# A change to a kernel

A Trainium2 kernel in Tile. Each change is traced through the code before it is run; then its result is given, and at the end why.

## The inputs

From the reference program:

~~~python
D_MODEL = 2048
BATCH = 1
SEQ = 512
DEPTH = 1
N_MEM = 256
EXPAND = 2
D_MIX = EXPAND * D_MODEL
N_GROUPS = 4
D_GROUP = D_MIX // N_GROUPS
CONV_WIDTH = 31
SHORT_CONV_WIDTH = 3
HYENA_ORDER = 2
HYENA_DIRS = 2
HYENA_BANDS = 16
HYENA_EMB = 1 + 2 * HYENA_BANDS
HYENA_FFN = 64
HYENA_FAST_DECAY = -math.log(1e-2) / 0.3
HYENA_SLOW_DECAY = -math.log(1e-2) / 1.5
MEM_HEADS = 4
MEM_HEAD_DIM = D_GROUP // MEM_HEADS
N_IN = 2 * D_GROUP + D_GROUP + (HYENA_ORDER + 1) * D_GROUP + D_GROUP + D_MIX
EPS = 1e-6
kernel_name = "hybrid_conv_fourier_hyena_memattn_encoder"
_drawn_inputs = setup_inputs
def setup_inputs(seed: int = 0) -> dict:
    key = jax.random.key(seed)
    ks = iter(jax.random.split(key, 40))
    f32 = jnp.float32
    def nrm(shape, scale):
        return scale * jax.random.normal(next(ks), shape, f32)
    def gain(shape):
        return 1.0 + nrm(shape, 0.05)
    G = D_GROUP
    decay_base = jnp.linspace(HYENA_SLOW_DECAY, HYENA_FAST_DECAY, G, dtype=f32)
    return {
        "x": nrm((BATCH, SEQ, D_MODEL), 1.0),
        "mem": nrm((BATCH, N_MEM, D_MODEL), 1.0),
        "positions": jnp.arange(SEQ, dtype=jnp.int32),
        "mem_norm_g": gain((D_MODEL,)),
        "pre_norm_g": gain((DEPTH, D_MODEL)),
        "post_norm_g": gain((DEPTH, D_MODEL)),
        "w_in": nrm((DEPTH, D_MODEL, N_IN), D_MODEL ** -0.5),
        "conv_dw_w": nrm((DEPTH, CONV_WIDTH, G), CONV_WIDTH ** -0.5),
        "conv_dw_b": nrm((DEPTH, G), 0.02),
        "conv_ln_g": gain((DEPTH, G)),
        "conv_ln_b": nrm((DEPTH, G), 0.02),
        "conv_pw_w": nrm((DEPTH, G, G), G ** -0.5),
        "conv_pw_b": nrm((DEPTH, G), 0.02),
        "fnet_w": nrm((DEPTH, G, G), G ** -0.5),
        "fnet_b": nrm((DEPTH, G), 0.02),
        "hy_short_w": nrm((DEPTH, SHORT_CONV_WIDTH, 3 * G), SHORT_CONV_WIDTH ** -0.5),
        "hy_short_b": nrm((DEPTH, 3 * G), 0.02),
        "hy_fw1": nrm((DEPTH, HYENA_EMB, HYENA_FFN), HYENA_EMB ** -0.5),
        "hy_fb1": nrm((DEPTH, HYENA_FFN), 0.1),
        "hy_freq1": gain((DEPTH, HYENA_FFN)),
        "hy_fw2": nrm((DEPTH, HYENA_FFN, HYENA_FFN), HYENA_FFN ** -0.5),
        "hy_fb2": nrm((DEPTH, HYENA_FFN), 0.1),
        "hy_freq2": gain((DEPTH, HYENA_FFN)),
        "hy_fw3": nrm((DEPTH, HYENA_FFN, HYENA_ORDER * HYENA_DIRS * G), HYENA_FFN ** -0.5),
        "hy_decay": decay_base * (1.0 + nrm((DEPTH, HYENA_ORDER, HYENA_DIRS, G), 0.1)),
        "hy_skip": nrm((DEPTH, HYENA_ORDER, G), 0.5),
        "mem_wk": nrm((DEPTH, D_MODEL, G), D_MODEL ** -0.5),
        "mem_wv": nrm((DEPTH, D_MODEL, G), D_MODEL ** -0.5),
        "group_norm_g": gain((DEPTH, D_MIX)),
        "w_out": nrm((DEPTH, D_MIX, D_MODEL), D_MIX ** -0.5),
    }
def setup_inputs(seed=0):
    import zlib
    import numpy as np
    out = dict(_drawn_inputs(seed))
    spreads = {}
    factors = {'conv_dw_b': 4.332,
     'conv_ln_g': 8.849,
     'conv_ln_b': 22.35,
     'conv_pw_b': 15.351,
     'fnet_b': 5.454,
     'hy_freq1': 3.427,
     'hy_freq2': 4.387,
     'hy_short_b': 3.517}
    for name, (base, spread) in spreads.items():
        noise = np.random.default_rng([zlib.crc32(name.encode()), seed]).standard_normal(out[name].shape)
        drawn = base * np.exp(spread * noise) if base else spread * noise
        out[name] = __import__('jax').numpy.asarray(drawn.astype(out[name].dtype))
    for name, factor in factors.items():
        out[name] = (out[name] * factor).astype(out[name].dtype)
    return out
~~~

## The kernel

This version passes the check below. Parts that the changes do not touch are left out, as marked.

~~~python
import math
from contextlib import ExitStack
import numpy as np
import concourse.bass as bass
import concourse.tile as tile
from concourse import mybir
from concourse.masks import make_identity
from concourse._compat import with_exitstack
F32 = mybir.dt.float32
F32R = mybir.dt.float32r
I32 = mybir.dt.int32
AF = mybir.ActivationFunctionType
ALU = mybir.AluOpType
AX = mybir.AxisListType
PSUM = bass.MemoryType.PSUM
DRAM = bass.MemoryType.DRAM
P = 128
L = 512
D = 2048
G = 1024
NM = 256
KD = D // P
CT = G // P
W31 = 31
PARS = (("small", 8), ("sh_b", 24), ("sh_w", 72), ("skip", 16), ("conv_b", 8), ("conv_w", 248), ("grp_g", 32), ("ln_g", 8), ("ln_b", 8), ("pw_b", 8), ("fn_b", 8))
NPAR = sum(n for _, n in PARS)
CONV1 = (0, 2, 4, 6)
EPS = 1e-6
MAGIC = 12582912.0
# ... lines 30 to 34 left out
def encoder_kernel(ctx: ExitStack, tc: tile.TileContext, a: dict, out: bass.AP):
    nc = tc.nc
    act, dve, pool, pe, sp = nc.scalar, nc.vector, nc.gpsimd, nc.tensor, nc.sync
    mul, add, sub = ALU.mult, ALU.add, ALU.subtract
    cst = ctx.enter_context(tc.tile_pool(name="cst", bufs=1))
    xgp = ctx.enter_context(tc.tile_pool(name="xgp", bufs=1))
    stg = ctx.enter_context(tc.tile_pool(name="stg", bufs=3))
    yp = ctx.enter_context(tc.tile_pool(name="yp", bufs=1))
    psf = ctx.enter_context(tc.tile_pool(name="psf", bufs=2, space=PSUM))
    psg = ctx.enter_context(tc.tile_pool(name="psg", bufs=6, space=PSUM))
    drm = ctx.enter_context(tc.tile_pool(name="drm", bufs=1, space=DRAM))
    kdm = drm.tile([P, CT, 256], F32, tag="kdm", name="kdm")
    vdm = drm.tile([P, 2, 1024], F32, tag="vdm", name="vdm")
    qdm = drm.tile([P, CT, 512], F32, tag="qdm", name="qdm")
    uid = [0]
    def nm(s):
        uid[0] += 1
        return f"{s}_{uid[0]}"
    def pf():
        return psf.tile([P, 512], F32, tag="pf", name=nm("pf"))
    def pg():
        return psg.tile([P, 512], F32, tag="pg", name=nm("pg"))
    def ytile(i, dt=F32):
        return yp.tile([P, 4, 512], dt, tag=f"y{i}", name=nm(f"y{i}"))
    def split(h, l, src, scale=None):
        if scale is None:
            act.activation(h, src, AF.Copy)
            dve.tensor_tensor(l, src, h, op=sub)
        else:
            act.activation(h, src, AF.Copy, scale=scale)
            dve.scalar_tensor_tensor(l, src, scale, h, op0=mul, op1=sub)
    def load(src, n=1024):
        raw = stg.tile([P, 1024], F32, tag="raw", name=nm("raw"))
        sp.dma_start(raw[:, :n], src)
        return raw
    def wsplit(src, n=512):
        h = stg.tile([P, 512], F32R, tag="wh", name=nm("wh"))
        l = stg.tile([P, 512], F32R, tag="wl", name=nm("wl"))
        split(h[:, :n], l[:, :n], src)
        return h, l
    def mm3(ps, wh, wl, xh, xl, start, stop):
        pe.matmul(ps, wh, xh, start=start, stop=False)
        pe.matmul(ps, wh, xl, start=False, stop=False)
        pe.matmul(ps, wl, xh, start=False, stop=stop)
    xts = [ytile(4 + i) for i in range(4)]
    norm_g = cst.tile([P, 2, KD], F32, tag="norm_g", name="norm_g")
    sp.dma_start(norm_g, a["norm_g"])
    mem_g, pre_g = norm_g[:, 0, :], norm_g[:, 1, :]
    par = cst.tile([P, NPAR], F32, tag="par", name="par")
    off = 0
    pv = {}
    for n_, w_ in PARS:
        pv[n_] = par[:, off:off + w_]
        off += w_
    conv_w = pv["conv_w"].rearrange("p (c t) -> p c t", c=CT)
    sh_w = pv["sh_w"].rearrange("p (c t) -> p c t", t=3)
    skip = pv["skip"].rearrange("p (o c) -> p o c", o=2)
    conv_b, ln_g, ln_b, pw_b, fn_b, sh_b, grp_g, small = (pv[n_] for n_ in ("conv_b", "ln_g", "ln_b", "pw_b", "fn_b", "sh_b", "grp_g", "small"))
    ident = cst.tile([P, P], F32, tag="ident", name="ident")
    make_identity(nc, ident)
    ones = cst.tile([P, P], F32, tag="ones", name="ones")
    dve.memset(ones, 1.0)
    epsc = cst.tile([P, 1], F32, tag="epsc", name="epsc")
    dve.memset(epsc, EPS)
    def rstd_of(pn, n, scale):
        r = cst.tile([P, 4], F32, tag="rstd", name=nm("rstd"), bufs=2)[:, 0:n]
        act.activation(r, pn, AF.Sqrt, bias=epsc, scale=scale)
        dve.reciprocal(r, r)
        return r
    def spread(dst, r, n, bank=None):
        pbc = (bank or pg)()
        for j in range(n):
            d = cst.tile([P, P], F32, tag="diag", name=nm("diag"), bufs=2)
# ... lines 108 to 110 left out
    def column_sums(pn, src, n, first, last):
        for j in range(n):
            pe.matmul(pn[:, j:j + 1], src[:, P * j:P * j + P], ones[:, 0:1], start=first and j == 0, stop=last and j == n - 1)
    hH = xgp.tile([P, KD, 512], F32R, tag="hH", name="hH")
    hL = xgp.tile([P, KD, 512], F32R, tag="hL", name="hL")
    h2s = cst.tile([P, 512], F32R, tag="rsg", name="h2s")
    w0 = ctx.enter_context(ExitStack())
    wp = w0.enter_context(tc.tile_pool(name="wx", bufs=2))
    def wt(tag, shape=(P, 512), dt=F32, bufs=2):
        return wp.tile(list(shape), dt, tag=tag, name=nm(tag), bufs=bufs)
# ... lines 121 to 124 left out
    cnt = [0]
    def mem_tile(k, stats):
        i = cnt[0] % 4
        cnt[0] += 1
        mt = ma[:, i // 2, 256 * (i % 2):256 * (i % 2) + 256]
        sp.dma_start(mt, a["memT"][:, k, :])
        mh, ml = mb[:, 2 * i, :], mb[:, 2 * i + 1, :]
        split(mh, ml, mt, mem_g[:, k:k + 1])
        if stats:
            if k == 0:
                act.activation(macc, mt, AF.Square)
            else:
                sq = wt("msq", (P, 256))
                act.activation(sq, mt, AF.Square)
                pool.tensor_tensor(macc, sq, macc, op=add)
        return mh, ml
    def mem_keys(k, mh, ml, raw):
        for hf in range(2):
            wh, wl = wsplit(raw[:, 512 * hf:512 * hf + 512])
            for m in range(4):
                s = slice(P * m, P * m + P)
                c = 4 * hf + m
                mm3(psk[c // 2][:, 256 * (c % 2):256 * (c % 2) + 256], wh[:, s], wl[:, s], mh, ml, k == 0 and c % 2 == 0, k == KD - 1 and c % 2 == 1)
    def mem_values(hf, mh, ml, raw, first, last):
        wh, wl = wsplit(raw)
        for m in range(2):
            s = slice(P * m, P * m + P)
            mm3(psv[hf][m], mh[:, s], ml[:, s], wh, wl, first, last)
    def mem_store(dst, ps, i):
        t = ma[:, 2 + i % 2, :]
        act.activation(t, ps, AF.Copy)
        sp.dma_start(dst, t)
# ... lines 157 to 177 left out
    negt = cst.tile([P, 4], F32, tag="negt", name="negt")
    def filter_net():
# ... lines 180 to 205 left out
        act.activation(h2t[64:], h2[64:], AF.Copy)
        dve.tensor_tensor(h2s[64:], h2[64:], h2t[64:], op=sub)
    psk = [pg() for _ in range(4)]
    psv = [[pg(), pg()], None]
    for k in range(8):
        mh, ml = mem_tile(k, True)
        raw = load(a["wk"][k])
        mem_keys(k, mh, ml, raw)
        raw = load(a["wv"][k][:, 0:512], 512)
        sp.dma_start(xts[k // 2][:, 2 * (k % 2):2 * (k % 2) + 2, :], a["xT"][:, 2 * k:2 * k + 2, :])
        mem_values(0, mh, ml, raw[:, 0:512], k == 0, False)
        if k == 1:
            filter_net()
        for i in range(2):
            x_ = xts[k // 2][:, 2 * (k % 2) + i, :]
            if k == 0 and i == 0:
                act.activation(xacc, x_, AF.Square)
            else:
                sq = wt("sq")
                act.activation(sq, x_, AF.Square)
                pool.tensor_tensor(xacc, sq, xacc, op=add)
    def project(b):
        ps = pf()
        for c in range(2):
            raw = load(a["w_std"][b, :, 1024 * c:1024 * c + 1024])
            for hf in range(2):
                wh, wl = wsplit(raw[:, 512 * hf:512 * hf + 512])
                for kk in range(4):
                    k = 8 * c + 4 * hf + kk
                    s = slice(P * kk, P * kk + P)
                    mm3(ps, wh[:, s], wl[:, s], hH[:, k, :], hL[:, k, :], k == 0, k == KD - 1)
        return ps
    cinv = cst.tile([P, 2, CT], F32, tag="cinv", name="cinv")
    kdr = [[drm.tile([P, 2, 4, 256], F32, tag=f"kd{cb}{o}", name=f"kd{cb}{o}") for o in range(2)] for cb in range(4)]
    pn = pf()
    column_sums(pn, xacc, 4, True, True)
    rs = wt("rs", bufs=1)
    spread(rs, rstd_of(pn[:, 0:4], 4, 1.0 / D), 4, pf)
    psv[1] = [pf(), pf()]
    for k in range(KD):
        hk = wt("hk")
        dve.scalar_tensor_tensor(hk, xts[k // 4][:, k % 4, :], pre_g[:, k:k + 1], rs, op0=mul, op1=mul)
        split(hH[:, k, :], hL[:, k, :], hk)
        if k % 2 == 0:
            kk = 8 + k // 2
            mh, ml = mem_tile(kk, True)
            raw = load(a["wk"][kk])
            mem_keys(kk, mh, ml, raw)
            raw = load(a["wv"][kk])
            for hf in range(2):
                mem_values(hf, mh, ml, raw[:, 512 * hf:512 * hf + 512], hf == 1 and kk == 8, hf == 0 and kk == KD - 1)
    for c in range(4):
        mem_store(kdm[:, 2 * c:2 * c + 2, :].rearrange("p a b -> p (a b)"), psk[c], c)
    for m in range(2):
        mem_store(vdm[:, m, 0:512], psv[0][m], m)
    rm = cst.tile([P, 2], F32, tag="rm", name="rm")
    pn = pg()
    column_sums(pn, macc, 2, True, True)
    dve.tensor_copy(rm, rstd_of(pn[:, 0:2], 2, 1.0 / D))
    for k in range(8):
        mh, ml = mem_tile(k, False)
        raw = load(a["wv"][k][:, 512:1024], 512)
        mem_values(1, mh, ml, raw[:, 0:512], False, k == 7)
    for m in range(2):
        mem_store(vdm[:, m, 512:1024], psv[1][m], m)
    w0.close()
    wv = ctx.enter_context(ExitStack())
    vxp = wv.enter_context(tc.tile_pool(name="vxp", bufs=1))
    w0 = ctx.enter_context(ExitStack())
    wp = w0.enter_context(tc.tile_pool(name="wp0", bufs=2))
    tabH = ytile(0, F32R).rearrange("p a b -> p (a b)")
    tabL = ytile(1, F32R).rearrange("p a b -> p (a b)")
    for i in range(2):
        raw = load(a["etab"][:, 1024 * i:1024 * i + 1024])
        for hf in range(2):
            s = slice(1024 * i + 512 * hf, 1024 * i + 512 * hf + 512)
            split(tabH[:, s], tabL[:, s], raw[:, 512 * hf:512 * hf + 512])
    n2 = cst.tile([P, 2, CT], F32, tag="n2", name="n2")
    pk = ytile(6)
    py = ytile(7)
    def filter_piece(cb, o, fh, fl, adec):
        abH = ytile(4 - 2 * o, F32R)
        abL = ytile(5 - 2 * o, F32R)
        acc = py[:, o, :]
        for jt in range(4):
            ps = pg()
            pe.matmul(ps, h2s[:, P * jt:P * jt + P], fh, start=True, stop=False)
            pe.matmul(ps, h2s[:, P * jt:P * jt + P], fl, start=False, stop=True)
            ex = wt("ex")
            act.activation(ex, adec, AF.Exp, scale=negt[:, jt:jt + 1])
            ft = wt("ft")
            dve.tensor_tensor(ft, ps, ex, op=mul)
            if jt == 0:
                dve.memset(ft[0:1, 256:512], 0.0)
            ab = wt("ab")
            dve.tensor_tensor(ab[:, :256], ft[:, :256], ft[:, 256:], op=add)
            dve.tensor_tensor(ab[:, 256:], ft[:, :256], ft[:, 256:], op=sub)
            if jt == 0:
                act.activation(acc, ft, AF.Square)
            else:
                sq = wt("fsq")
                act.activation(sq, ft, AF.Square)
                pool.tensor_tensor(acc, sq, acc, op=add)
            split(abH[:, jt, :], abL[:, jt, :], ab)
        for rt in range(2):
            pse, pso = pg(), pg()
            for par, pst in ((0, pse), (1, pso)):
                for cs in range(2):
                    for kt in range(2):
                        base = 1024 * cs + 512 * par + 256 * kt + P * rt
                        s = slice(base, base + P)
                        v = slice(256 * cs, 256 * cs + 256)
                        mm3(pst[:, v], tabH[:, s], tabL[:, s], abH[:, 2 * par + kt, v], abL[:, 2 * par + kt, v], kt == 0, kt == 1)
            sb = py[:, 2 + rt, :]
            act.activation(sb, pse, AF.Copy)
            kt_ = pk[:, 2 * rt:2 * rt + 2, :].rearrange("p a (c n) -> p (a c) n", c=2)
            sbv = sb.rearrange("p (c n) -> p c n", c=2)
            psv = pso.rearrange("p (c n) -> p c n", c=2)
            dve.tensor_tensor(kt_[:, 0::2, :], sbv, psv, op=add)
            dve.tensor_tensor(kt_[:, 1::2, :], sbv, psv, op=sub)
            sp.dma_start(kdr[cb][o][:, rt], kt_)
        pn = pg()
        for c in range(2):
            pe.matmul(pn[:, c:c + 1], acc[:, P * c:P * c + P], ones[:, 0:1], start=True, stop=False)
            pe.matmul(pn[:, c:c + 1], acc[:, 256 + P * c:256 + P * c + P], ones[:, 0:1], start=False, stop=True)
        dve.tensor_copy(n2[:, o, 2 * cb:2 * cb + 2], pn[:, 0:2])
    def query_early(i):
        ps = project(40 + i)
        t = cst.tile([P, 512], F32, tag="sgt", name=nm("sgt"))
        act.activation(t, ps, AF.Copy)
        sp.dma_start(qdm[:, i, :], t)
    for cb in range(4):
        for o in range(2):
            s = slice(512 * o, 512 * o + 512)
            rawf = wt("rawf")
            sp.dma_start(rawf[:64], a["fw3"][cb, :, s])
            sp.dma_start(rawf[64:], a["fw3"][cb, :, s])
            adec = wt("adec")
            sp.dma_start(adec, a["decay"][cb, s].partition_broadcast(P))
            dve.scalar_tensor_tensor(adec, adec, -1.0, adec, op0=mul, op1=ALU.max)
            fh = wt("fwH", dt=F32R)
            fl = wt("fwL", dt=F32R)
            split(fh, fl, rawf)
            filter_piece(cb, o, fh, fl, adec)
            if o == 1:
                query_early(cb)
    n2f = n2.rearrange("p a b -> p (a b)")
    cvf = cinv.rearrange("p a b -> p (a b)")
    act.activation(cvf, n2f, AF.Sqrt, bias=epsc)
    dve.reciprocal(cvf, cvf)
    dve.tensor_scalar(cvf, cvf, 1.0 / 1024.0, None, op0=mul)
    w0.close()
    def group_square(src, acc, sqt, first):
        if first:
            act.activation(acc, src, AF.Square)
        else:
            act.activation(sqt, src, AF.Square)
            pool.tensor_tensor(acc, sqt, acc, op=add)
    def channel_rstd(dst, acc):
        pn = pg()
        column_sums(pn, acc, 4, True, True)
        spread(dst, rstd_of(pn[:, 0:4], 4, 1.0 / G), 4)
    def sgtile():
        return cst.tile([P, 512], F32, tag="sgt", name=nm("sgt"))
    def group_norm(g, acc, tiles):
        r = cst.tile([P, 512], F32, tag="rsg", name=nm("rsg"))
        channel_rstd(r, acc)
        for ct in range(CT):
            y = tiles[ct // 4][:, ct % 4, :]
            dve.scalar_tensor_tensor(y, y, grp_g[:, CT * g + ct:CT * g + ct + 1], r, op0=mul, op1=mul)
    acch = [ytile(6), ytile(7)]
    csum = cst.tile([P, 512], F32, tag="gacc", name="csum", bufs=2)
    def conv_tile(ct, ub):
        pv = project(2 * ct)
        pg = project(2 * ct + 1)
        sg = sgtile()
        act.activation(sg, pg, AF.Sigmoid)
        u = ub[:, ct % 3, :]
        dve.tensor_tensor(u[:, 15:15 + L], pv, sg, op=mul)
        o = acch[ct // 4][:, ct % 4, :]
        act.activation(o, u[:, 0:L], AF.Identity, scale=conv_w[:, ct, 0:1], bias=conv_b[:, ct:ct + 1])
        for t in range(1, W31):
            dve.scalar_tensor_tensor(o, u[:, t:t + L], conv_w[:, ct, t:t + 1], o, op0=mul, op1=add)
        if ct == 1:
            pool.tensor_tensor(csum, o, acch[0][:, 0, :], op=add)
        elif ct > 1:
            pool.tensor_tensor(csum, o, csum, op=add)
    ub = yp.tile([P, 3, 544], F32, tag="y5", name="ubuf")
    dve.memset(ub, 0.0)
    mtab = yp.tile([P, 2, 2, 512], F32R, tag="y4", name="mtab")
    raw = load(a["mtab"])
    for i in range(2):
        split(mtab[:, 0, i, :], mtab[:, 1, i, :], raw[:, 512 * i:512 * i + 512])
    yC = [ytile(0), ytile(1)]
    kb = [ytile(2), ytile(3)]
    w1 = ctx.enter_context(ExitStack())
    wp = w1.enter_context(tc.tile_pool(name="wp1", bufs=2))
    def short(b, j):
        ps = project(b)
        t = vxp.tile([P, 512], F32, tag="vx", name=nm("vx"), bufs=5)
# ... lines 406 to 409 left out
    MH = [mtab[:, 0, i, :].rearrange("p (s r) -> p s r", s=2) for i in range(2)]
    ML = [mtab[:, 1, i, :].rearrange("p (s r) -> p s r", s=2) for i in range(2)]
    def long_conv(z, g, dst, o, ct):
        i = 2 * ct + o
        kt_ = kb[i % 3 // 2][:, 2 * (i % 3 % 2):2 * (i % 3 % 2) + 2, :].rearrange("p a b -> p (a b)").rearrange("p (r c n) -> p r c n", r=2, c=4)
        cs = slice(P * (ct % 2), P * (ct % 2) + P)
        for rt in range(2):
            sp.dma_start(kt_[:, rt], kdr[ct // 2][o][:, rt, :, cs])
        pq = wt("pq")
        dve.tensor_tensor(pq[:, 0:256], z[:, 0::2], z[:, 511::-2], op=add)
        dve.tensor_tensor(pq[:, 256:512], z[:, 0::2], z[:, 511::-2], op=sub)
        pt = pg()
        for st in range(2):
            for f in range(2):
                pe.transpose(pt[:, 256 * st + P * f:256 * st + P * f + P], pq[:, 256 * f + P * st:256 * f + P * st + P], ident)
        tH = wt("tH", dt=F32R)
        tL = wt("tL", dt=F32R)
        split(tH, tL, pt)
        tHv = tH.rearrange("p (s f n) -> p s f n", s=2, f=2)
        tLv = tL.rearrange("p (s f n) -> p s f n", s=2, f=2)
        pu, px = pg(), pg()
        for m, pst in ((0, pu), (1, px)):
            for rt in range(2):
                o_ = pst[:, 256 * rt:256 * rt + 256]
                for st in range(2):
                    s = slice(P * rt, P * rt + P)
                    if m == 0:
                        xh, xl = tHv[:, st], tLv[:, st]
                    else:
                        xh, xl = tHv[:, st, ::-1, :], tLv[:, st, ::-1, :]
                    mm3(o_, MH[m][:, st, s], ML[m][:, st, s], xh, xl, st == 0, st == 1)
        puv = pu.rearrange("p (r c n) -> p r c n", r=2, c=2)
        pxv = px.rearrange("p (r c n) -> p r c n", r=2, c=2)
        kc, ks = kt_[:, :, 0:2, :], kt_[:, :, 2:4, :]
        uH, uL, vH, vL = (wt(t, (P, 2, 2, P), F32R, 1) for t in ("uH", "uL", "vH", "vL"))
        for yh, yl, k1, k2, op in ((uH, uL, kc, ks, add), (vH, vL, ks, kc, sub)):
            p1 = wt("pp", (P, 2, 2, P), bufs=3)
            p2 = wt("pp", (P, 2, 2, P), bufs=3)
            dve.tensor_tensor(p1, puv, k1, op=mul)
            dve.tensor_tensor(p2, pxv, k2, op=mul)
            if op == add:
                dve.tensor_tensor(p1, p1, p2, op=add)
            else:
                dve.tensor_tensor(p1, p2, p1, op=sub)
            split(yh, yl, p1)
        pd = pg()
        for f in range(2):
            o_ = pd[:, 256 * f:256 * f + 256]
            n = 0
            for m, yh, yl, c in ((0, uH, uL, f), (1, vH, vL, 1 - f)):
                for rt in range(2):
                    mm3(o_, yh[:, rt, c, :], yl[:, rt, c, :], MH[m][:, rt, :], ML[m][:, rt, :], n == 0, n == 3)
                    n += 1
        ci = cinv[:, o, ct:ct + 1]
        dsb = wt("dsb", (P, 256))
        act.activation(dsb, pd[:, 256:512], AF.Copy, scale=ci)
        yc = wt("yc")
        dve.scalar_tensor_tensor(yc[:, 0::2], pd[:, 0:256], ci, dsb, op0=mul, op1=add)
        dve.scalar_tensor_tensor(yc[:, 511::-2], pd[:, 0:256], ci, dsb, op0=mul, op1=sub)
        dve.scalar_tensor_tensor(yc, z, skip[:, o, ct:ct + 1], yc, op0=mul, op1=add)
        dve.tensor_tensor(dst, yc, g, op=mul)
    gacc = cst.tile([P, 512], F32, tag="gacc", name="gaccC", bufs=2)
    for ct in range(CT):
        v = short(16 + 3 * ct, ct)
        x1 = short(16 + 3 * ct + 1, CT + ct)
        x2 = short(16 + 3 * ct + 2, 2 * CT + ct)
        z = kb[1][:, 2 + ct % 2, :]
        long_conv(v, x1, z, 0, ct)
        y = yC[ct // 4][:, ct % 4, :]
        long_conv(z, x2, y, 1, ct)
        group_square(y, gacc, wt("pp", (P, 2, 2, P), bufs=3).rearrange("p a b c -> p (a b c)"), ct == 0)
        if ct in CONV1:
            conv_tile(CONV1.index(ct), ub)
    for i in range(4, CT):
        query_early(i)
    group_norm(2, gacc, yC)
    w1.close()
    wv.close()
    def gate(g, ct, tiles):
        ps = project(48 + CT * g + ct)
        sg = sgtile()
        act.activation(sg, ps, AF.Silu)
        y = tiles[ct // 4][:, ct % 4, :]
        dve.tensor_tensor(y, y, sg, op=mul)
    w2 = ctx.enter_context(ExitStack())
    wp = w2.enter_context(tc.tile_pool(name="wp2", bufs=1))
# ... lines 496 to 500 left out
    w2i = ctx.enter_context(ExitStack())
    wp = w2i.enter_context(tc.tile_pool(name="wp2a", bufs=2))
    yB = [ytile(4), ytile(5)]
    acc5 = wt("acc5", (P, 258), bufs=1)
    psE = [pg() for _ in range(4)]
    psO = [pg() for _ in range(2)]
    for k in range(KD):
        raw = load(a["w_f"][k])
        h = wt("fh")
        pool.tensor_tensor(h, hH[:, k, :].bitcast(F32), hL[:, k, :].bitcast(F32), op=add)
        heo = wt("heo", (P, 514))
        dve.tensor_tensor(heo[:, 1:256], h[:, 1:256], h[:, 511:256:-1], op=add)
        dve.tensor_copy(heo[:, 0:257:256], h[:, 0:257:256])
        dve.memset(heo[:, 257:259], 0.0)
        dve.tensor_tensor(heo[:, 259:514], h[:, 1:256], h[:, 511:256:-1], op=sub)
        jh = wt("jh", (P, 514), F32R)
        jl = wt("jl", (P, 514), F32R)
        split(jh, jl, heo)
        if k == 0:
            dve.tensor_scalar(acc5, heo[:, 0:258], raw[:, 512:513], None, op0=mul)
        else:
            dve.scalar_tensor_tensor(acc5, heo[:, 0:258], raw[:, 512:513], acc5, op0=mul, op1=add)
        we = wt("we")
        pool.tensor_tensor(we, raw[:, 512:1024], raw[:, 0:512], op=add)
        act.activation(we[:, 0:1], raw[:, 0:1], AF.Copy)
        pool.tensor_tensor(raw[:, 0:512], raw[:, 0:512], raw[:, 512:1024], op=sub)
        weH, weL = wsplit(we)
        woH, woL = wsplit(raw[:, 0:512])
        for m in range(4):
            s = slice(P * m, P * m + P)
            mm3(psE[m][:, 0:258], weH[:, s], weL[:, s], jh[:, 0:258], jl[:, 0:258], k == 0, k == KD - 1)
        if k % 4 == 2:
            gate(2, k // 4, yC)
        for m in range(4):
            s = slice(P * m, P * m + P)
            mm3(psO[m // 2][:, 256 * (m % 2):256 * (m % 2) + 256], woH[:, s], woL[:, s], jh[:, 258:514], jl[:, 258:514], k == 0 and m % 2 == 0, k == KD - 1 and m % 2 == 1)
    p5 = pg()
    pe.matmul(p5[:, 0:258], ones, acc5, start=True, stop=True)
# ... lines 539 to 545 left out
    wp = w2i.enter_context(tc.tile_pool(name="wp2b", bufs=2))
# ... lines 547 to 550 left out
    NS = ((0, 128), (128, 256), (130, 258))
# ... lines 552 to 554 left out
        raw = load(a["cg"][c], 512)
# ... lines 556 to 569 left out
    for c in range(4):
        raw = load(a["sg"][c], 512)
        th, tl = wsplit(raw[:, 0:512])
        for n in range(2):
            s = slice(P * n, P * n + P)
            mm3(psS[n], ooH[:, c, s], ooL[:, c, s], th, tl, c == 0, c == 3)
    gate(2, 4, yC)
    gate(2, 5, yC)
    teH = wpo.tile([P, 3, 514], F32R, tag="eeH", name="teH")
    teL = wpo.tile([P, 3, 514], F32R, tag="eeL", name="teL")
    for n in range(3):
        split(teH[:, n, 0:512], teL[:, n, 0:512], psT[n])
        split(teH[:, n, 512:514], teL[:, n, 512:514], psX[:, 2 * n:2 * n + 2])
    toH = wpo.tile([P, 2, 512], F32R, tag="ooH", name="toH")
    toL = wpo.tile([P, 2, 512], F32R, tag="ooL", name="toL")
    for n in range(2):
        split(toH[:, n, :], toL[:, n, :], psS[n])
    conv_tile(4, ub)
    raw = load(a["cl"], 774)
    clH = wt("clH", (P, 3, 258), F32R, 1)
    clL = wt("clL", (P, 3, 258), F32R, 1)
    split(clH.rearrange("p a b -> p (a b)"), clL.rearrange("p a b -> p (a b)"), raw[:, 0:774])
    raw = load(a["sl"], 512)
    slH, slL = wsplit(raw[:, 0:512])
    fabH = wt("faH", (P, 5, 258), F32R, 1)
    fabL = wt("faL", (P, 5, 258), F32R, 1)
    fob = yp.tile([P, 2, 4, 256], F32R, tag="y2", name="fob")
    fobH, fobL = fob[:, 0], fob[:, 1]
    for k in range(5):
        ps = pg()
        s = slice(P * k, P * k + P) if k < 4 else slice(385, 513)
        for n in range(3):
            mm3(ps[:, 0:258], teH[:, n, s], teL[:, n, s], clH[:, n, :], clL[:, n, :], n == 0, n == 2)
        split(fabH[:, k, :], fabL[:, k, :], ps[:, 0:258])
        if k < 4:
            ps = pg()
            for n in range(2):
                v = slice(256 * n, 256 * n + 256)
                mm3(ps[:, 0:256], toH[:, n, s], toL[:, n, s], slH[:, v], slL[:, v], n == 0, n == 1)
            split(fobH[:, k, :], fobL[:, k, :], ps[:, 0:256])
    gate(2, 6, yC)
    gate(2, 7, yC)
    gacc = cst.tile([P, 512], F32, tag="gacc", name="gaccB", bufs=2)
    for hf in range(2):
        psE = [pg() for _ in range(4)]
        psO = [pg() for _ in range(2)]
        for k in range(4):
            raw = load(a["fw"][hf, k])
            we = wt("we", bufs=1)
            wo = wt("wo", bufs=1)
            pool.tensor_tensor(we, raw[:, 512:1024], raw[:, 0:512], op=add)
            pool.tensor_tensor(wo, raw[:, 0:512], raw[:, 512:1024], op=sub)
            if k == 0:
                act.activation(we[0:1, :], raw[0:1, 0:512], AF.Copy)
                rx = stg.tile([P, 1024], F32, tag="raw", name=nm("rx"))
                dve.memset(rx[:, 0:512], 0.0)
                sp.dma_start(rx[127:128, 0:512], a["fw"][hf, 0][0:1, 512:1024])
                xh, xl = wsplit(rx[:, 0:512])
                for m in range(4):
                    s = slice(P * m, P * m + P)
                    mm3(psE[m][:, 0:258], xh[:, s], xl[:, s], fabH[:, 4, :], fabL[:, 4, :], True, False)
            weH, weL = wsplit(we)
            woH, woL = wsplit(wo)
            for m in range(4):
                s = slice(P * m, P * m + P)
                mm3(psE[m][:, 0:258], weH[:, s], weL[:, s], fabH[:, k, :], fabL[:, k, :], False, k == 3)
                mm3(psO[m // 2][:, 256 * (m % 2):256 * (m % 2) + 256], woH[:, s], woL[:, s], fobH[:, k, :], fobL[:, k, :], k == 0 and m % 2 == 0, k == 3 and m % 2 == 1)
        for m in range(4):
            ct = 4 * hf + m
            bia = fn_b[:, ct:ct + 1]
            y = yB[hf][:, m, :]
            osb = wt("ob", (P, 256), bufs=1)
            act.activation(osb, psO[m // 2][:, 256 * (m % 2):256 * (m % 2) + 256], AF.Copy)
            dve.scalar_tensor_tensor(y[:, 0:256], psE[m][:, 0:256], bia, osb, op0=add, op1=sub)
            dve.scalar_tensor_tensor(y[:, 511:256:-1], psE[m][:, 1:256], bia, osb[:, 1:256], op0=add, op1=add)
            dve.tensor_scalar(y[:, 256:257], psE[m][:, 256:257], bia, None, op0=add)
            group_square(y, gacc, wt("we", bufs=1), ct == 0)
    group_norm(1, gacc, yB)
    w2i.close()
    w2.close()
    yM = [ytile(2), ytile(3)]
    w3 = ctx.enter_context(ExitStack())
    wp = w3.enter_context(tc.tile_pool(name="wp3", bufs=2))
    gacc = cst.tile([P, 512], F32, tag="gacc", name="gaccM", bufs=2)
    def query(hd):
        kf = wt("kf", (P, 2, 256), bufs=1)
        vf = wt("vf", (P, 2, 256), bufs=1)
        qf = wt("qf", (P, 2, 512), bufs=1)
        sp.dma_start(kf, kdm[:, 2 * hd:2 * hd + 2, :])
        sp.dma_start(vf, vdm[:, :, 256 * hd:256 * hd + 256])
        sp.dma_start(qf, qdm[:, 2 * hd:2 * hd + 2, :])
        kH = wt("kH", (P, 2, 256), F32R, 1)
        kL = wt("kL", (P, 2, 256), F32R, 1)
        vH = wt("vH", (P, 2, 256), F32R, 1)
        vL = wt("vL", (P, 2, 256), F32R, 1)
        qH = wt("qH", (P, 2, 512), F32R, 1)
        qL = wt("qL", (P, 2, 512), F32R, 1)
        for d in range(2):
            split(qH[:, d, :], qL[:, d, :], qf[:, d, :], 1.0 / 16.0)
        for d in range(2):
            dve.tensor_tensor(kf[:, d, :], kf[:, d, :], rsm, op=mul)
        split(kH, kL, kf)
        for m in range(2):
            split(vH[:, m, :], vL[:, m, :], vf[:, m, :], rm[:, m:m + 1])
        return kH, kL, vH, vL, qH, qL
    def attend(hd, kH, kL, vH, vL, qH, qL):
        pT = [pg(), pg()]
        for qt in range(4):
            ps = pg()
            for d in range(2):
                s = slice(P * qt, P * qt + P)
                mm3(ps[:, 0:256], qH[:, d, s], qL[:, d, s], kH[:, d, :], kL[:, d, :], d == 0, d == 1)
            st = wt("st", (P, 4), bufs=4)
            dve.tensor_reduce(st[:, 0:1], ps[:, 0:256], axis=AX.X, op=ALU.max, negate=True)
            pr = wt("pr", (P, 256), bufs=3)
            act.activation(pr, ps[:, 0:256], AF.Exp, bias=st[:, 0:1], accum_out=st[:, 1:2])
            dve.reciprocal(st[:, 2:3], st[:, 1:2])
            dve.tensor_scalar(pr, pr, st[:, 2:3], None, op0=mul)
            for m in range(2):
                pe.transpose(pT[m][:, P * qt:P * qt + P], pr[:, P * m:P * m + P], ident)
        po = [pg(), pg()]
        for m in range(2):
            tH = wt("aH", dt=F32R, bufs=1)
            tL = wt("aL", dt=F32R, bufs=1)
            split(tH, tL, pT[m])
            for d in range(2):
                s = slice(P * d, P * d + P)
                mm3(po[d], vH[:, m, s], vL[:, m, s], tH, tL, m == 0, m == 1)
        for d in range(2):
            ct = 2 * hd + d
            y = yM[ct // 4][:, ct % 4, :]
            act.activation(y, po[d], AF.Copy)
            group_square(y, gacc, wt("sq", bufs=1), ct == 0)
    rsm = wt("rsm", (P, 256), bufs=1)
    spread(rsm, rm, 2)
    ub2 = wt("ub2", (P, 3, 544), bufs=1)
    dve.memset(ub2, 0.0)
    for hd in range(4):
        attend(hd, *query(hd))
        if 5 + hd < CT:
            conv_tile(5 + hd, ub2)
        for i in range(2):
            gate(1, 2 * hd + i, yB)
    group_norm(3, gacc, yM)
    w3.close()
    w5 = ctx.enter_context(ExitStack())
    wp = w5.enter_context(tc.tile_pool(name="wp5", bufs=1))
    lnt = wt("lnt", (P, 4, 512), bufs=1)
    uH = wt("uH", (P, CT, 512), F32R, 1)
    uL = wt("uL", (P, CT, 512), F32R, 1)
    mean = lnt[:, 0, :]
    rstd = lnt[:, 1, :]
# ... lines 722 to 726 left out
    vacc = cst.tile([P, 512], F32, tag="gacc", name="vacc", bufs=2)
    for ct in range(CT):
# ... lines 729 to 734 left out
    for ct in range(CT):
# ... lines 736 to 742 left out
    gacc = cst.tile([P, 512], F32, tag="gacc", name="gaccA", bufs=2)
    for hf in range(2):
        accs = [pg() for _ in range(4)]
        for kp in range(4):
# ... lines 747 to 758 left out
    group_norm(0, gacc, yA)
    for ct in range(CT):
        gate(0, ct, yA)
    w5.close()
    ys = {0: yA, 1: yB, 2: yC, 3: yM}
    w4 = ctx.enter_context(ExitStack())
    wp = w4.enter_context(tc.tile_pool(name="wp4", bufs=3))
    ssq = cst.tile([P, 4, 4], F32, tag="ssq", name="ssq")
    xres = xgp.tile([P, 4, 4, 512], F32, tag="hH", name="xres")
    og = xgp.tile([P, 4, 4, 512], F32, tag="hL", name="og")
    for m in range(4):
        sp.dma_start(xres[:, m].rearrange("p a b -> p (a b)"), a["x"][P * m:P * m + P, :])
    order = [CT * g + ct for g in (2, 1, 3, 0) for ct in range(CT)]
    for r in range(4):
        accs = [pg() for _ in range(4)] if r % 2 == 0 else [pg(), pg(), pf(), pf()]
        gb = wt("gb", bufs=2)
        sp.dma_start(gb, a["post_g"][512 * r:512 * r + 512].partition_broadcast(P))
        for kp in range(16):
            raw = load(a["wo"][r, order[2 * kp] // 2])
            for kk in range(2):
                k = order[2 * kp + kk]
                wh, wl = wsplit(raw[:, 512 * kk:512 * kk + 512])
                jh = wt("jh", dt=F32R, bufs=3)
                jl = wt("jl", dt=F32R, bufs=3)
                split(jh, jl, ys[k // CT][k % CT // 4][:, k % 4, :])
                for m in range(4):
                    s = slice(P * m, P * m + P)
                    mm3(accs[m], jh[:, s], jl[:, s], wh, wl, kp + kk == 0, 2 * kp + kk == 31)
        for m in range(4):
            act.activation(og[:, m, r, :], accs[m], AF.Square, accum_out=ssq[:, m, r:r + 1])
            dve.tensor_tensor(og[:, m, r, :], accs[m], gb, op=mul)
        if r == 2:
            warm = cst.tile([P, 1], F32, tag="warm", name="warm")
            act.activation(warm, ssq[:, 0, 2:3], AF.Sqrt)
    for m in range(4):
        t = cst.tile([P, 1], F32, tag="st", name=nm("st"), bufs=2)
        dve.tensor_reduce(t, ssq[:, m, :], axis=AX.X, op=add)
        rst = rstd_of(t, 1, 1.0 / D)
        act.activation(og[:, m, 3, :], og[:, m, 3, :], AF.Copy, scale=rst)
        pool.tensor_tensor(xres[:, m, 3, :], xres[:, m, 3, :], og[:, m, 3, :], op=add)
        for r in range(3):
            dve.scalar_tensor_tensor(xres[:, m, r, :], og[:, m, r, :], rst, xres[:, m, r, :], op0=mul, op1=add)
        for hf in range(2):
            sp.dma_start(out[P * m:P * m + P, 1024 * hf:1024 * hf + 1024], xres[:, m, 2 * hf:2 * hf + 2, :].rearrange("p a b -> p (a b)"))
    w4.close()
def _tables():
    i = np.arange(256)
    th = np.pi * np.outer(4 * i + 1, 4 * i + 1) / 2048.0
    m = np.stack([np.cos(th) + np.sin(th), np.cos(th) - np.sin(th)])
    t = {"mtab": m.reshape(2, 2, P, 256).transpose(2, 0, 1, 3).reshape(P, 1024)}
    phi = np.pi * (4 * i + 1) / 1024.0
    e = np.stack([f(np.outer(2 * i + par, phi)) for f in (np.cos, np.sin) for par in (0, 1)])
    t["etab"] = e.reshape(4, 2, P, 256).transpose(2, 0, 1, 3).reshape(P, 2048)
    c = np.arange(512)
    ang = 2.0 * np.pi * (np.outer(c, c) % 1024) / 1024.0
    alt = np.tile((-1.0) ** c / P, (P, 1))
    t["cg"] = np.concatenate([np.cos(ang).reshape(4, P, 512), alt[None]])
    t["sg"] = np.sin(ang).reshape(4, P, 512)
    cgx = np.zeros((P, 5, 2))
    cgx[:, :4, 0] = ((-1.0) ** np.arange(P))[:, None]
    cgx[:, 4, 0] = 1.0 / P
    t["cgx"] = cgx.reshape(P, 10)
    sc = 1.0 / math.sqrt(L * G)
    cl = np.zeros((3 * P, 258))
    n, l = np.arange(257), np.arange(257)
    cos = sc * np.cos(2.0 * np.pi * (np.outer(n, l) % 512) / 512.0)
    cl[:256, :257] = cos[:256]
    cl[2 * P + 126, :257] = cos[256]
    t["cl"] = cl.reshape(3, P, 258).transpose(1, 0, 2).reshape(P, 774)
    n = np.arange(256)
    sl = sc * np.sin(2.0 * np.pi * (np.outer(n, n) % 512) / 512.0)
    t["sl"] = sl.reshape(2, P, 256).transpose(1, 0, 2).reshape(P, 512)
    band = np.zeros((33, 3))
    b = np.linspace(1e-4, 15.0, 16)
    band[:16, 0] = b
    band[16:32, 0] = b
    band[:16, 1] = 0.25
    band[:16, 2] = 0.5 * np.pi
    t["band"] = band
    return {k: np.ascontiguousarray(v.astype(np.float32)) for k, v in t.items()}
def _arrange(inp):
    v = {k: np.asarray(x) for k, x in inp.items()}
    def cm(x, n=None):
        return x.reshape(-1, P).T
# ... lines 843 to 850 left out
    for ct in range(CT):
        cols += [P * ct, G + P * ct]
    for ct in range(CT):
# ... lines 854 to 879 left out
    par["small"] = sm
    r["par"] = np.concatenate([par[k].reshape(P, w) for k, w in PARS], axis=1)
    fwp = np.zeros((P, 2, P), np.float32)
    fwp[:32, 0, :64] = v["hy_fw1"][0][1:]
    fwp[32, 0, :64] = v["hy_fw1"][0][0]
    fwp[:64, 1, :64] = fwp[:64, 1, 64:] = v["hy_fw2"][0]
    r["fwp"] = fwp
    r["fw3"] = v["hy_fw3"][0].reshape(64, 2, 2, 4, 256).transpose(3, 0, 1, 2, 4).reshape(4, 64, 1024)
    r["decay"] = v["hy_decay"][0].reshape(2, 2, 4, 256).transpose(2, 0, 1, 3).reshape(4, 1024)
    pos = v["positions"].reshape(2, P, 2)
    r["pos"] = np.concatenate([np.tile(pos.transpose(2, 0, 1).reshape(1, L), (P, 1)), pos.transpose(1, 2, 0).reshape(P, 4)], axis=1)
    r["wk"] = v["mem_wk"][0].reshape(KD, P, G)
    r["wv"] = v["mem_wv"][0].reshape(KD, P, G)
    r["wo"] = v["w_out"][0].reshape(16, 2, P, 4, 512).transpose(3, 0, 2, 1, 4).reshape(4, 16, P, 1024)
    r.update(t)
    return {k: np.ascontiguousarray(x) for k, x in r.items()}
def _program(arrays):
    import concourse.bacc as bacc
    nc = bacc.Bacc("TRN2", target_bir_lowering=False, num_devices=1)
    aps = {k: nc.dram_tensor(f"in_{k}_dram", x.shape, mybir.dt.from_np(x.dtype), kind="ExternalInput").ap() for k, x in arrays.items()}
    out = nc.dram_tensor("out_0_dram", (L, D), F32, kind="ExternalOutput").ap()
# ... lines 901 to 903 left out
def kernel(**inputs):
    from concourse.bass_utils import run_bass_kernel_spmd
    arrays = _arrange(inputs)
    nc = _program(arrays)
    r = run_bass_kernel_spmd(nc, [{f"in_{k}_dram": x for k, x in arrays.items()}], core_ids=[0])
    return r.results[0]["out_0_dram"].reshape(1, L, D)
~~~

## The check

Each version is built for the chip and then run in the instruction-level simulator with its race detector on. The run must end, and the outputs must be finite and agree with the reference within bounds. A version can fail by a data race, a semaphore race, a deadlock, NaN or inf, wrong values, a read of memory that it has not written, or a refusal by the build. The simulator fills memory that was never written with NaN and refuses most reads of bytes that still belong to an earlier tile. Tile gives a tile its slot at its first write; tiles of one tag take their slots in the order in which the code first writes them, while other ready work may be reordered; a deadlock over slots is found when the kernel is built. The race detector takes semaphore waits and drains, with what follows from them, as order. Queue order serves between TensorE's matmuls and transposes, except in the row-tile case below; on another engine it does not order a compute instruction's write after an earlier compute instruction's read, whatever the distance. It also counts as data races, when nothing orders them, two engines on one PSUM bank and 32-partition quadrant, reads included; two matmuls from different row tiles of one tiling mode into one bank and quadrant; and two Pool instructions in which different Q7 cores both read or both write the same 16 partitions, the cores being counted from each operand's start partition. A wait on an engine's compute instruction covers its earlier compute instructions. Most reads of SBUF or PSUM bytes last written under another tensor's name are refused, padding included.

## Change 1, to the kernel above

~~~diff
--- before.py
+++ after.py
@@ -46,6 +46,7 @@
     kdm = drm.tile([P, CT, 256], F32, tag="kdm", name="kdm")
     vdm = drm.tile([P, 2, 1024], F32, tag="vdm", name="vdm")
     qdm = drm.tile([P, CT, 512], F32, tag="qdm", name="qdm")
+    ddr = drm.tile([4, 1024], F32, tag="ddr", name="ddr")
     uid = [0]
     def nm(s):
         uid[0] += 1
@@ -96,6 +97,8 @@
     dve.memset(ones, 1.0)
     epsc = cst.tile([P, 1], F32, tag="epsc", name="epsc")
     dve.memset(epsc, EPS)
+    warm = cst.tile([P, 1], F32, tag="warm", name="warm")
+    act.activation(warm, epsc, AF.Square)
     def rstd_of(pn, n, scale):
         r = cst.tile([P, 4], F32, tag="rstd", name=nm("rstd"), bufs=2)[:, 0:n]
         act.activation(r, pn, AF.Sqrt, bias=epsc, scale=scale)
@@ -209,7 +212,11 @@
     psv = [[pg(), pg()], None]
     for k in range(8):
         mh, ml = mem_tile(k, True)
-        raw = load(a["wk"][k])
+        if k == 0:
+            raw = load(a["wk"][k][:, 0:512], 512)
+            sp.dma_start(raw[:, 512:1024], a["wk"][k][:, 512:1024])
+        else:
+            raw = load(a["wk"][k])
         mem_keys(k, mh, ml, raw)
         raw = load(a["wv"][k][:, 0:512], 512)
         sp.dma_start(xts[k // 2][:, 2 * (k % 2):2 * (k % 2) + 2, :], a["xT"][:, 2 * k:2 * k + 2, :])
@@ -237,6 +244,17 @@
         return ps
     cinv = cst.tile([P, 2, CT], F32, tag="cinv", name="cinv")
     kdr = [[drm.tile([P, 2, 4, 256], F32, tag=f"kd{cb}{o}", name=f"kd{cb}{o}") for o in range(2)] for cb in range(4)]
+    tabH = ytile(0, F32R).rearrange("p a b -> p (a b)")
+    tabL = ytile(1, F32R).rearrange("p a b -> p (a b)")
+    for i in range(2):
+        raw = load(a["etab"][:, 1024 * i:1024 * i + 1024])
+        for hf in range(2):
+            s = slice(1024 * i + 512 * hf, 1024 * i + 512 * hf + 512)
+            split(tabH[:, s], tabL[:, s], raw[:, 512 * hf:512 * hf + 512])
+    dec = wt("dec", (P, 32), bufs=1)
+    sp.dma_start(dec, a["decay"])
+    dve.scalar_tensor_tensor(dec, dec, -1.0, dec, op0=mul, op1=ALU.max)
+    sp.dma_start(ddr.rearrange("a (b n) -> (a b) n", n=32), dec)
     pn = pf()
     column_sums(pn, xacc, 4, True, True)
     rs = wt("rs", bufs=1)
@@ -262,24 +280,18 @@
     pn = pg()
     column_sums(pn, macc, 2, True, True)
     dve.tensor_copy(rm, rstd_of(pn[:, 0:2], 2, 1.0 / D))
-    for k in range(8):
-        mh, ml = mem_tile(k, False)
-        raw = load(a["wv"][k][:, 512:1024], 512)
-        mem_values(1, mh, ml, raw[:, 0:512], False, k == 7)
-    for m in range(2):
-        mem_store(vdm[:, m, 512:1024], psv[1][m], m)
     w0.close()
     wv = ctx.enter_context(ExitStack())
     vxp = wv.enter_context(tc.tile_pool(name="vxp", bufs=1))
     w0 = ctx.enter_context(ExitStack())
     wp = w0.enter_context(tc.tile_pool(name="wp0", bufs=2))
-    tabH = ytile(0, F32R).rearrange("p a b -> p (a b)")
-    tabL = ytile(1, F32R).rearrange("p a b -> p (a b)")
-    for i in range(2):
-        raw = load(a["etab"][:, 1024 * i:1024 * i + 1024])
-        for hf in range(2):
-            s = slice(1024 * i + 512 * hf, 1024 * i + 512 * hf + 512)
-            split(tabH[:, s], tabL[:, s], raw[:, 512 * hf:512 * hf + 512])
+    def late_values():
+        for k in range(8):
+            mh, ml = mem_tile(k, False)
+            raw = load(a["wv"][k][:, 512:1024], 512)
+            mem_values(1, mh, ml, raw[:, 0:512], False, k == 7)
+        for m in range(2):
+            mem_store(vdm[:, m, 512:1024], psv[1][m], m)
     n2 = cst.tile([P, 2, CT], F32, tag="n2", name="n2")
     pk = ytile(6)
     py = ytile(7)
@@ -296,7 +308,7 @@
             ft = wt("ft")
             dve.tensor_tensor(ft, ps, ex, op=mul)
             if jt == 0:
-                dve.memset(ft[0:1, 256:512], 0.0)
+                pool.memset(ft[0:1, 256:512], 0.0)
             ab = wt("ab")
             dve.tensor_tensor(ab[:, :256], ft[:, :256], ft[:, 256:], op=add)
             dve.tensor_tensor(ab[:, 256:], ft[:, :256], ft[:, 256:], op=sub)
@@ -341,14 +353,15 @@
             sp.dma_start(rawf[:64], a["fw3"][cb, :, s])
             sp.dma_start(rawf[64:], a["fw3"][cb, :, s])
             adec = wt("adec")
-            sp.dma_start(adec, a["decay"][cb, s].partition_broadcast(P))
-            dve.scalar_tensor_tensor(adec, adec, -1.0, adec, op0=mul, op1=ALU.max)
+            sp.dma_start(adec, ddr[cb, s].partition_broadcast(P))
             fh = wt("fwH", dt=F32R)
             fl = wt("fwL", dt=F32R)
             split(fh, fl, rawf)
             filter_piece(cb, o, fh, fl, adec)
-            if o == 1:
-                query_early(cb)
+            if cb + o == 0:
+                late_values()
+            elif cb < 2 or o == 0 and cb == 2:
+                query_early(2 * cb + o - 1)
     n2f = n2.rearrange("p a b -> p (a b)")
     cvf = cinv.rearrange("p a b -> p (a b)")
     act.activation(cvf, n2f, AF.Sqrt, bias=epsc)
@@ -375,13 +388,15 @@
             dve.scalar_tensor_tensor(y, y, grp_g[:, CT * g + ct:CT * g + ct + 1], r, op0=mul, op1=mul)
     acch = [ytile(6), ytile(7)]
     csum = cst.tile([P, 512], F32, tag="gacc", name="csum", bufs=2)
-    def conv_tile(ct, ub):
+    def conv_proj(ct, ub):
         pv = project(2 * ct)
         pg = project(2 * ct + 1)
         sg = sgtile()
         act.activation(sg, pg, AF.Sigmoid)
         u = ub[:, ct % 3, :]
         dve.tensor_tensor(u[:, 15:15 + L], pv, sg, op=mul)
+    def conv_taps(ct, ub):
+        u = ub[:, ct % 3, :]
         o = acch[ct // 4][:, ct % 4, :]
         act.activation(o, u[:, 0:L], AF.Identity, scale=conv_w[:, ct, 0:1], bias=conv_b[:, ct:ct + 1])
         for t in range(1, W31):
@@ -479,7 +494,8 @@
         long_conv(z, x2, y, 1, ct)
         group_square(y, gacc, wt("pp", (P, 2, 2, P), bufs=3).rearrange("p a b c -> p (a b c)"), ct == 0)
         if ct in CONV1:
-            conv_tile(CONV1.index(ct), ub)
+            conv_proj(CONV1.index(ct), ub)
+            conv_taps(CONV1.index(ct), ub)
     for i in range(4, CT):
         query_early(i)
     group_norm(2, gacc, yC)
@@ -501,13 +517,15 @@
     w2i = ctx.enter_context(ExitStack())
     wp = w2i.enter_context(tc.tile_pool(name="wp2a", bufs=2))
     yB = [ytile(4), ytile(5)]
+    ubm = yp.tile([P, 3, 544], F32, tag="y3", name="ubm")
+    dve.memset(ubm, 0.0)
     acc5 = wt("acc5", (P, 258), bufs=1)
     psE = [pg() for _ in range(4)]
     psO = [pg() for _ in range(2)]
     for k in range(KD):
         raw = load(a["w_f"][k])
         h = wt("fh")
-        pool.tensor_tensor(h, hH[:, k, :].bitcast(F32), hL[:, k, :].bitcast(F32), op=add)
+        dve.tensor_tensor(h, hH[:, k, :].bitcast(F32), hL[:, k, :].bitcast(F32), op=add)
         heo = wt("heo", (P, 514))
         dve.tensor_tensor(heo[:, 1:256], h[:, 1:256], h[:, 511:256:-1], op=add)
         dve.tensor_copy(heo[:, 0:257:256], h[:, 0:257:256])
@@ -521,9 +539,9 @@
         else:
             dve.scalar_tensor_tensor(acc5, heo[:, 0:258], raw[:, 512:513], acc5, op0=mul, op1=add)
         we = wt("we")
-        pool.tensor_tensor(we, raw[:, 512:1024], raw[:, 0:512], op=add)
+        dve.tensor_tensor(we, raw[:, 512:1024], raw[:, 0:512], op=add)
         act.activation(we[:, 0:1], raw[:, 0:1], AF.Copy)
-        pool.tensor_tensor(raw[:, 0:512], raw[:, 0:512], raw[:, 512:1024], op=sub)
+        dve.tensor_tensor(raw[:, 0:512], raw[:, 0:512], raw[:, 512:1024], op=sub)
         weH, weL = wsplit(we)
         woH, woL = wsplit(raw[:, 0:512])
         for m in range(4):
@@ -584,7 +602,7 @@
     toL = wpo.tile([P, 2, 512], F32R, tag="ooL", name="toL")
     for n in range(2):
         split(toH[:, n, :], toL[:, n, :], psS[n])
-    conv_tile(4, ub)
+    conv_proj(4, ubm)
     raw = load(a["cl"], 774)
     clH = wt("clH", (P, 3, 258), F32R, 1)
     clL = wt("clL", (P, 3, 258), F32R, 1)
@@ -617,8 +635,8 @@
             raw = load(a["fw"][hf, k])
             we = wt("we", bufs=1)
             wo = wt("wo", bufs=1)
-            pool.tensor_tensor(we, raw[:, 512:1024], raw[:, 0:512], op=add)
-            pool.tensor_tensor(wo, raw[:, 0:512], raw[:, 512:1024], op=sub)
+            dve.tensor_tensor(we, raw[:, 512:1024], raw[:, 0:512], op=add)
+            dve.tensor_tensor(wo, raw[:, 0:512], raw[:, 512:1024], op=sub)
             if k == 0:
                 act.activation(we[0:1, :], raw[0:1, 0:512], AF.Copy)
                 rx = stg.tile([P, 1024], F32, tag="raw", name=nm("rx"))
@@ -645,6 +663,7 @@
             dve.tensor_scalar(y[:, 256:257], psE[m][:, 256:257], bia, None, op0=add)
             group_square(y, gacc, wt("we", bufs=1), ct == 0)
     group_norm(1, gacc, yB)
+    conv_taps(4, ubm)
     w2i.close()
     w2.close()
     yM = [ytile(2), ytile(3)]
@@ -707,7 +726,8 @@
     for hd in range(4):
         attend(hd, *query(hd))
         if 5 + hd < CT:
-            conv_tile(5 + hd, ub2)
+            conv_proj(5 + hd, ub2)
+            conv_taps(5 + hd, ub2)
         for i in range(2):
             gate(1, 2 * hd + i, yB)
     group_norm(3, gacc, yM)
@@ -769,28 +789,7 @@
     for m in range(4):
         sp.dma_start(xres[:, m].rearrange("p a b -> p (a b)"), a["x"][P * m:P * m + P, :])
     order = [CT * g + ct for g in (2, 1, 3, 0) for ct in range(CT)]
-    for r in range(4):
-        accs = [pg() for _ in range(4)] if r % 2 == 0 else [pg(), pg(), pf(), pf()]
-        gb = wt("gb", bufs=2)
-        sp.dma_start(gb, a["post_g"][512 * r:512 * r + 512].partition_broadcast(P))
-        for kp in range(16):
-            raw = load(a["wo"][r, order[2 * kp] // 2])
-            for kk in range(2):
-                k = order[2 * kp + kk]
-                wh, wl = wsplit(raw[:, 512 * kk:512 * kk + 512])
-                jh = wt("jh", dt=F32R, bufs=3)
-                jl = wt("jl", dt=F32R, bufs=3)
-                split(jh, jl, ys[k // CT][k % CT // 4][:, k % 4, :])
-                for m in range(4):
-                    s = slice(P * m, P * m + P)
-                    mm3(accs[m], jh[:, s], jl[:, s], wh, wl, kp + kk == 0, 2 * kp + kk == 31)
-        for m in range(4):
-            act.activation(og[:, m, r, :], accs[m], AF.Square, accum_out=ssq[:, m, r:r + 1])
-            dve.tensor_tensor(og[:, m, r, :], accs[m], gb, op=mul)
-        if r == 2:
-            warm = cst.tile([P, 1], F32, tag="warm", name="warm")
-            act.activation(warm, ssq[:, 0, 2:3], AF.Sqrt)
-    for m in range(4):
+    def finish(m):
         t = cst.tile([P, 1], F32, tag="st", name=nm("st"), bufs=2)
         dve.tensor_reduce(t, ssq[:, m, :], axis=AX.X, op=add)
         rst = rstd_of(t, 1, 1.0 / D)
@@ -798,9 +797,36 @@
         pool.tensor_tensor(xres[:, m, 3, :], xres[:, m, 3, :], og[:, m, 3, :], op=add)
         for r in range(3):
             dve.scalar_tensor_tensor(xres[:, m, r, :], og[:, m, r, :], rst, xres[:, m, r, :], op0=mul, op1=add)
-        for hf in range(2):
-            sp.dma_start(out[P * m:P * m + P, 1024 * hf:1024 * hf + 1024], xres[:, m, 2 * hf:2 * hf + 2, :].rearrange("p a b -> p (a b)"))
-    w4.close()
+            if r == 1:
+                sp.dma_start(out[P * m:P * m + P, 0:1024], xres[:, m, 0:2, :].rearrange("p a b -> p (a b)"))
+        for r in (2, 3):
+            sp.dma_start(out[P * m:P * m + P, 512 * r:512 * r + 512], xres[:, m, r, :])
+    rounds = [(0, (0, 1, 2, 3)), (1, (0, 1, 2, 3)), (2, (0, 1, 2, 3)), (3, (0, 1)), (3, (2, 3))]
+    for r, ms in rounds:
+        accs = {m: (pg if r % 2 == 0 or m < 2 else pf)() for m in ms}
+        gb = wt("gb", bufs=2)
+        sp.dma_start(gb, a["post_g"][512 * r:512 * r + 512].partition_broadcast(P))
+        c0, c1 = P * ms[0], P * ms[-1] + P
+        for kp in range(16):
+            if ms[0] == 2 and kp in (3, 6):
+                finish(kp // 3 - 1)
+            raw = load(a["wo"][r, order[2 * kp] // 2])
+            for kk in range(2):
+                k = order[2 * kp + kk]
+                wh, wl = wsplit(raw[:, 512 * kk:512 * kk + 512])
+                jh = wt("jh", dt=F32R, bufs=3)
+                jl = wt("jl", dt=F32R, bufs=3)
+                split(jh[:, c0:c1], jl[:, c0:c1], ys[k // CT][k % CT // 4][:, k % 4, c0:c1])
+                for m in ms:
+                    s = slice(P * m, P * m + P)
+                    mm3(accs[m], jh[:, s], jl[:, s], wh, wl, kp + kk == 0, 2 * kp + kk == 31)
+        for m in ms:
+            act.activation(og[:, m, r, :], accs[m], AF.Square, accum_out=ssq[:, m, r:r + 1])
+            dve.tensor_tensor(og[:, m, r, :], accs[m], gb, op=mul)
+        if r == 2:
+            act.activation(warm, ssq[:, 0, 2:3], AF.Sqrt)
+    finish(2)
+    finish(3)
 def _tables():
     i = np.arange(256)
     th = np.pi * np.outer(4 * i + 1, 4 * i + 1) / 2048.0
@@ -885,7 +911,7 @@
     fwp[:64, 1, :64] = fwp[:64, 1, 64:] = v["hy_fw2"][0]
     r["fwp"] = fwp
     r["fw3"] = v["hy_fw3"][0].reshape(64, 2, 2, 4, 256).transpose(3, 0, 1, 2, 4).reshape(4, 64, 1024)
-    r["decay"] = v["hy_decay"][0].reshape(2, 2, 4, 256).transpose(2, 0, 1, 3).reshape(4, 1024)
+    r["decay"] = v["hy_decay"][0].reshape(2, 2, 4, 256).transpose(2, 0, 1, 3).reshape(P, 32)
     pos = v["positions"].reshape(2, P, 2)
     r["pos"] = np.concatenate([np.tile(pos.transpose(2, 0, 1).reshape(1, L), (P, 1)), pos.transpose(1, 2, 0).reshape(P, 4)], axis=1)
     r["wk"] = v["mem_wk"][0].reshape(KD, P, G)
~~~

### Trace

1. Hunks in order.
   - `ddr`: new DRAM tile [4, 1024].
   - `warm` moves to the start, with an ACT `Square` of `epsc`.
   - `wk[0]` arrives by two DMAs into one `raw`.
   - `tabH`/`tabL` (tags y0, y1) are built before the rms sums. `dec` [P, 32] in pool wx is made absolute and stored to `ddr`.
   - The last value loop and its stores become `late_values`, called after the first filter piece.
   - The memset of `ft` goes to Pool.
   - `adec` is read from `ddr`. `query_early` gets new indices.
   - `conv_tile` is split into `conv_proj` and `conv_taps`. `ubm` (tag y3) serves tile 4, whose taps run after `group_norm(1)`.
   - Five Pool adds and subtracts go to DVE.
   - The output loop becomes five rounds with `finish(m)` inside; `w4.close()` goes.
   - Host `decay` becomes [128, 32].

2. `warm`: `act.activation(warm, epsc, AF.Square)` reads `epsc` after `dve.memset(epsc, EPS)`, a cross-engine dependency that Tile orders. The later `act.activation(warm, ssq[:, 0, 2:3], AF.Sqrt)` writes the same tile. No printed line reads `warm`. Its tag already existed in `cst`, so no bytes are added.

3. `wk[0]`: `load(..., 512)` fills columns 0:512 and the added DMA fills 512:1024. `mem_keys` reads 0:512 at hf 0 and 512:1024 at hf 1, so both halves are written first.

4. Decay layout. The host array is (4, 1024) row-major, 4096 values, now reshaped to (128, 32), so row 32a+b holds values 32b..32b+31 of row a. `ddr.rearrange("a (b n) -> (a b) n", n=32)` has strides 1024 and 32 for a and b, which merge, since 32·32 = 1024. Thus `ddr[cb, s]` holds what `a["decay"][cb, s]` held. `dec` becomes max(-x, x), the same absolute value as before. Can the broadcast load run before the store has landed? `ddr` is a tile and every access uses its name, so a tracked write-then-read exists. The Trainium skill says DMAs on one queue are not ordered and the completion semaphore is needed; Tile places that wait for a tracked dependency. `dec` in wx is last read by that store, and `w0.close()` follows it.

5. Early tables. `tabH = ytile(0, F32R)` is first written before `column_sums(pn, xacc, ...)` and before the later `mem_tile` calls. Would another live tile hold y0 or y1? The printed holders until the filters end are `xts`, at y4 to y7, and later `abH`/`abL`, at y4, y5 or y2, y3, with `pk` and `py` at y6 and y7. The lines that make `ma`, `mb`, `macc` and `xacc` are left out, as is the body of `filter_net`. If `ma` were in y0, the table would wait for a release after `late_values` while filter piece 0 waits for the table. No printed line shows that placement. `yC = [ytile(0), ytile(1)]` is written only after the filters end.

6. `late_values`. Python scope: `psv` here is the enclosing list; `psv = pso.rearrange(...)` is local to `filter_piece`. `psv[1] = [pf(), pf()]` holds both pf banks from kk = 8 until the stores at k = 7. Does anything in between need a pf? `filter_piece(0, 0)` takes only `pg()`, and `query_early` runs from (0, 1) on, after the stores. The accumulation opens with `hf == 1 and kk == 8`, continues with `False`, and ends with `k == 7`. No other matmul enters those two banks in between.

7. `ma` and `mb` under `late_values`: piece (0, 0) uses y4, y5, y6 and y7; piece (0, 1) is the first to write y2 and y3, after `late_values` in code order. So tiles in y2 or y3 would be released in time. If they were in pool wx, the use would come after `w0.close()`; the allocating lines are left out and cannot be read. With `stats` False, `mem_tile` makes no wx tile. `cnt` continues at 16, so i runs 0, 1, 2, 3 and stays in rows 0 and 1 of `ma`; `mem_store` uses rows 2 and 3.

8. `query_early` indices: (0,1) gives 0, (1,0) gives 1, (1,1) gives 2, (2,0) gives 3. The later loop does 4 to 7. All eight rows of `qdm` are written.

9. Pool memset: `ft[0:1, 256:512]` is an SBUF tile, legal for Pool, starting at partition 0. DVE writes `ft` before it and reads it after, which Tile orders. The neighbouring Pool adds also start at partition 0, so the cores agree on partitions.

10. Pool to DVE. `h`, `we`, `wo` and the in-place `raw[:, 0:512]` are SBUF operands with equal start partitions. `act.activation(we[:, 0:1], raw[:, 0:1], AF.Copy)` reads `raw` before DVE overwrites it; that is a tracked write after a read across engines. In the second loop, `wo` has its own tile and ACT overwrites `we[0:1]` after DVE writes it, also tracked.

11. `ubm`: 3·544·4 = 6528 bytes in tag y3, below the 8192 bytes of a `ytile`, so yp does not grow. The previous y3 holder, `kb[1]`, is last used by `long_conv` before `group_norm(2)`. The next printed holder is `yM[1]`, written in `attend` after `conv_taps(4, ubm)`. Left-out lines 496-500, 539-545, 547-550, 552-554 and 556-569 might use y3, but none printed does; `fob` is in y2.

12. Tap ranges: tile 4 uses `ubm[:, 1, :]`, written at 15:527, with the pads zeroed by the memset. The last tap reads 30:542, inside 544. `acch[1]` (y7) is first written in `conv_taps(4)`; its former holder `py` ended with the filters. `csum` keeps one gacc slot throughout, while `gaccC`, `gaccB` and `gaccM` rotate through the other, so moving tile 4's add past `gaccB` creates no cycle: `gaccM` needs only `gaccB`'s release. `ub` (y5) is last used at CONV1 index 3, before `yB[1]` is written.

13. Output rounds. Banks: 4 pg, then 2 pg + 2 pf, then 4 pg, then 2 pg, then 2 pf. Each is released by its own Square and multiply, and there are 6 pg slots and 2 pf slots. For round (3, (2, 3)), c0 = 256 and c1 = 512; `split` writes `jh[:, 256:512]` and matmuls read 256:384 and 384:512. For (0, 1) the range is 0:256. No unwritten column is read. Start is at kp = kk = 0 and stop at 31 in each round.

14. `finish`: kp = 3 gives m = 0 and kp = 6 gives m = 1, only in the last round, when `ssq[:, 0:2, 0:4]` and `og[:, 0:2]` are complete. `finish(2)` and `finish(3)` follow it. The DMA of columns 0:1024 comes after r = 1; rows r = 2 and 3 leave after the DVE update and the Pool add. Each output element is written once: 1024 + 512 + 512. The tags `st` and `rstd` have two slots each and are consumed within each call.

15. The removed `w4.close()`: `w4` was entered into `ctx` last, so it closes first at exit, as `cst` also closes there. No printed code opens a pool after it.

16. Space: `dec` adds 128 bytes per partition to wx, whose total cannot be formed because lines are left out. Nothing else grows SBUF.

17. Weighing. No printed line gives a fault: the arithmetic is the same, all added dependencies are on tracked tiles, and the bank counts fit. The riskiest new access is `late_values` using `ma`/`mb` after the tables and the pool change. The line that nearly closes it is `abH = ytile(4 - 2 * o, F32R)`, since y2 and y3 stay free until o = 1; the allocation itself is unseen. The forecast is a pass, with a slot deadlock over y0 or y3 as the remaining risk.

Verdict before the run: it passes the check (chance of passing: 79 in 100).

### Result

The version passed the check.

## Why change 1 passed

A near version produced NaN or inf:

~~~text
NonfiniteError: qdm_77 has 65536 nan elements, 50%
~~~

From that version to this one:

~~~diff
--- before.py
+++ after.py
@@ -361,5 +361,5 @@
             if cb + o == 0:
                 late_values()
-            elif cb < 2 or o == 1 and cb == 2:
+            elif cb < 2 or o == 0 and cb == 2:
                 query_early(2 * cb + o - 1)
     n2f = n2.rearrange("p a b -> p (a b)")
~~~

The near version breaks the early query schedule. The code writes `qdm` row by row in `query_early(i)`, and the later loop `for i in range(4, CT)` covers only rows 4 to 7, so the filter loop must supply rows 0 to 3.

With `elif cb < 2 or o == 0 and cb == 2:` and index `2 * cb + o - 1`, the calls are (0,1) for 0, (1,0) for 1, (1,1) for 2 and (2,0) for 3. All eight rows are written before `query` loads them.

The near version has `o == 1 and cb == 2`. Its call at (2,1) gives index 4, so row 4 is stored twice and row 3 never. `sp.dma_start(qf, qdm[:, 2 * hd:2 * hd + 2, :])` at hd = 1 reads rows 2 and 3. One missing row is 128 · 512 = 65536 elements, half of the 131072 read, which matches the message's `65536 nan elements, 50%` on `qdm_77`.

The message names the tensor; that the load at hd = 1 is the read that raised it is likely. The deciding rule comes from the code: every row read must have been stored. The NaN comes from the check's fill of unwritten memory. A chip would read whatever DRAM held (not run).

The trace in hindsight. The forecast was right. Step 8 decided it: it lists indices 0, 1, 2, 3 and then 4 to 7, which is the row coverage that the near version lacks. Steps 5, 7, 11 and 16 rested partly on left-out lines: the allocations of `ma`, `mb`, `macc` and `xacc`, possible holders of y3, and the wx total. The pass settles that the build finds no slot deadlock over y0 or y3 and that `dec` fits. Step 17 ranked `late_values` as riskiest, whereas the near version failed at the index schedule that step 8 had closed.

To carry over. When a change re-times calls that fill rows of a buffer by a computed index under a condition, list every index the loop yields, add those of the remaining loop, and compare the set with the rows read later.
